# A change to a kernel

A Trainium2 kernel in Tile for eight cores. Each change is traced through the code before it is run; then its result is given, and at the end why.

## The inputs

From the reference program:

~~~python
D_MODEL = 1024
BATCH = 1
SEQ = 512
DEPTH = 2
N_MIXERS = 2
SSM_GROUP = 16
SSM_GROUPS = D_MODEL // SSM_GROUP
SSM_STATE = 64
CONV_WIDTH = 3
FFN_HIDDEN = ((8 * D_MODEL + 3 * 256 - 1) // (3 * 256)) * 256
N_SSM_LAYERS = (DEPTH + 1) // 2
N_CONV_LAYERS = DEPTH // 2
RMS_EPS = 1e-6
DT_MIN = 1e-3
DT_MAX = 1e-1
kernel_name = "hybrid_s5_shortconv_adaln"
~~~

The reference program's inputs, by name, type and shape, before any split over the cores:

~~~text
x: bfloat16 [1, 512, 1024]
c: bfloat16 [1, 1024]
norm1_g: bfloat16 [2, 1024]
norm2_g: bfloat16 [2, 1024]
w_ada: bfloat16 [2, 1024, 6144]
b_ada: bfloat16 [2, 6144]
ssm_a_re: bfloat16 [1, 64, 64]
ssm_a_im: bfloat16 [1, 64, 64]
ssm_log_step: bfloat16 [1, 64]
ssm_b_re: bfloat16 [1, 64, 64, 16]
ssm_b_im: bfloat16 [1, 64, 64, 16]
ssm_c_re: bfloat16 [1, 64, 16, 64]
ssm_c_im: bfloat16 [1, 64, 16, 64]
ssm_d: bfloat16 [1, 1024]
ssm_w_out: bfloat16 [1, 1024, 2048]
conv_w_in: bfloat16 [1, 1024, 3072]
conv_w: bfloat16 [1, 3, 1024]
conv_w_out: bfloat16 [1, 1024, 1024]
w_ffn_in: bfloat16 [2, 1024, 5632]
w_ffn_out: bfloat16 [2, 2816, 1024]
final_g: bfloat16 [1024]
~~~

## The kernel

This version passes the check below.

~~~python
from contextlib import ExitStack
import concourse.bass as bass
from concourse import mybir
F32 = mybir.dt.float32
BF16 = mybir.dt.bfloat16
AF = mybir.ActivationFunctionType
ALU = mybir.AluOpType
D = 1024
L = 512
H = 2
TH = L // H
FS = 352
FT = (128, 128, 96)
T = 8
NC = L // T
CH = NC // H
MAGIC = 12582912.0
TWO_PI = 6.283185307179586
C1 = 6.28125
C2 = 0.0019350051879882812
C3 = TWO_PI - C1 - C2
EPS = 1e-6
def input_shard_spec():
    c = ("core_a", "core_b", "hbm")
    return {
        "conv_w_out": (None, None, c),
        "w_ffn_out": (None, None, c),
        "ssm_a_re": (None, c, None),
        "ssm_a_im": (None, c, None),
        "ssm_log_step": (None, c),
        "ssm_b_re": (None, c, None, None),
        "ssm_b_im": (None, c, None, None),
        "ssm_c_re": (None, c, None, None),
        "ssm_c_im": (None, c, None, None),
        "ssm_d": (None, c),
        "conv_w": (None, None, c),
        "norm1_g": (None, c),
        "norm2_g": (None, c),
        "final_g": (c,),
    }
def kernel(tc, ins, outs):
    nc = tc.nc
    out = outs[0]
    v, s, g, te, sy = nc.vector, nc.scalar, nc.gpsimd, nc.tensor, nc.sync
    pid = sy.partition_id()
    own = pid * 128
    pid_g = g.partition_id()
    pid_s = s.partition_id()
    with (
        tc.sbuf_pool(name="const", bufs=1) as cp,
        tc.sbuf_pool(name="wts", bufs=1) as wp,
        tc.sbuf_pool(name="xch", bufs=1) as xp,
        tc.psum_pool(name="ps", bufs=8) as pp,
        ExitStack() as stack,
        tc.manual_schedule(),
    ):
        ep_cm = tc.sbuf_pool(name="early", bufs=1)
        ep = ep_cm.__enter__()
        def psum(shape, dt=F32, name="ps"):
            return pp.tile(shape, dt, name=name, tag="ps")
        ident_f = cp.tile([128, 128], F32, name="ident_f")
        ident = cp.tile([128, 128], BF16, name="ident")
        ones_f = cp.tile([128, 128], F32, name="ones_f")
        ones_b = cp.tile([128, 1], BF16, name="ones_b")
        mhalf = cp.tile([128, 4], F32, name="mhalf")
        mult = cp.tile([128, 74], F32, name="mult")
        BS = ep.tile([128, 2, 9, 4, 2, 16], BF16, name="BS")
        CC = ep.tile([128, 2, 9, 4, 2, 16], BF16, name="CC")
        KB = ep.tile([128, 8, 128], BF16, name="KB")
        U32 = mybir.dt.uint32
        v.memset(ones_f[:], 1.0)
        g.affine_select(out=ident_f[:], in_=ones_f[:], pattern=[[1, 128]], compare_op=ALU.is_equal,
                        fill=0.0, base=0, channel_multiplier=-1)
        g.iota(mult[:, 0:9], pattern=[[1, 9]], base=0, channel_multiplier=0, allow_small_or_imprecise_dtypes=True)
        g.iota(mult[:, 10:74], pattern=[[8, 64]], base=0, channel_multiplier=0, allow_small_or_imprecise_dtypes=True)
        v.memset(mult[:, 9:10], 0.5)
        v.memset(ones_b[:], 1.0)
        v.memset(mhalf[:], -0.5)
        eps_c = cp.tile([128, 1], F32, name="eps_c")
        v.memset(eps_c[:], EPS)
        v.memset(BS[:].rearrange("p a b c d e -> p (a b c d e)").bitcast(U32), 0)
        v.tensor_copy(out=ident[:], in_=ident_f[:])
        v.memset(CC[:].rearrange("p a b c d e -> p (a b c d e)").bitcast(U32), 0)
        warm = cp.tile([128, 1], F32, name="warm")
        s.activation(out=warm[:], in_=ones_f[:, 0:1], func=AF.Exp)
        rowsC = cp.tile([8, 128], BF16, name="rowsC")
        rowsA = cp.tile([14, 128], BF16, name="rowsA")
        rowsD = cp.tile([7, 128], BF16, name="rowsD")
        rowsB = cp.tile([12, 128], BF16, name="rowsB")
        ls42 = cp.tile([4, 2], BF16, name="ls42")
        xo = wp.tile([128, 4, 128], BF16, name="xo")
        Bri = cp.tile([128, 2, 4, 16], BF16, name="Bri")
        Cin = ep.tile([128, 2, 64], BF16, name="Cin")
        wada = wp.tile([128, 2, 6, 8, 128], BF16, name="wada")
        xv = ins["x"][0].rearrange("(t p) d -> p t d", p=128)
        adav = ins["w_ada"].rearrange("l (k p) (m c) -> p l m k c", p=128, m=6)
        def load_ada(l, m, after=False):
            if after:
                g.memset(wada[:, l, m, 0, 0:1], 0.0)
            sy.dma_start(out=wada[:, l, m], in_=adav[:, l, m, :, bass.ds(own, 128)])
        s.dma_start(out=xo[:], in_=xv[:, :, bass.ds(pid_s * 128, 128)])
        sy.dma_start(out=ls42[:], in_=ins["ssm_log_step"][0].rearrange("(q e) -> q e", e=2))
        sy.dma_start(out=rowsB[4:8, :], in_=ins["ssm_a_re"][0].rearrange("(q e) p -> q (e p)", e=2))
        sy.dma_start(out=rowsB[8:12, :], in_=ins["ssm_a_im"][0].rearrange("(q e) p -> q (e p)", e=2))
        s.dma_start(out=rowsC[:], in_=ins["c"].rearrange("o (k p) -> (o k) p", p=128))
        s.dma_start(out=Bri[:, 0], in_=ins["ssm_b_re"][0].rearrange("(q e) p h -> (e p) q h", e=2))
        s.dma_start(out=Bri[:, 1], in_=ins["ssm_b_im"][0].rearrange("(q e) p h -> (e p) q h", e=2))
        load_ada(0, 0)
        for r, nm in enumerate(("ssm_c_re", "ssm_c_im")):
            g.dma_start(out=Cin[:, r, :], in_=ins[nm][0].rearrange("g h p -> (g h) p"))
        g.dma_start(
            out=rowsA[0:12, :],
            in_=ins["b_ada"].rearrange("l (m c) -> (l m) c", m=6)[:, bass.ds(pid_g * 128, 128)],
        )
        g.dma_start(out=rowsA[12:14, :], in_=ins["norm1_g"][:, :])
        g.memset(KB[:].rearrange("p a b -> p (a b)").bitcast(U32), 0)
        wglu = wp.tile([128, 8, 2, 128], BF16, name="wglu")
        gv = ins["ssm_w_out"][0].rearrange("(k p) (m c) -> p k m c", p=128, m=2)
        wfi = [wp.tile([128, 8, 2, FS], BF16, name="wfi0"), None]
        wfo = [wp.tile([128, 8, 3, 128], BF16, name="wfo0"), None]
        wci = wp.tile([128, 8, 3, 128], BF16, name="wci")
        wco = wp.tile([128, 8, 128], BF16, name="wco")
        def load_fi(l, m, after=False, ks=(0, 4)):
            fv = ins["w_ffn_in"][l].rearrange("(k p) (m c) -> p k m c", p=128, m=2)
            for k in ks:
                if after:
                    g.memset(wfi[l][:, k, m, 0:1], 0.0)
                sy.dma_start(out=wfi[l][:, k : k + 4, m, :], in_=fv[:, k : k + 4, m, bass.ds(pid * FS, FS)])
        def load_fo(l, kt, after=False):
            r = FT[kt]
            if after:
                g.memset(wfo[l][0:r, 0, kt, 0:1], 0.0)
            ov = ins["w_ffn_out"][l].rearrange("(r f) c -> f r c", r=8)
            sy.dma_start(out=wfo[l][0:r, :, kt, :], in_=ov[kt * 128 : kt * 128 + r])
        cvv = ins["conv_w_in"][0].rearrange("(k p) (m c) -> p k m c", p=128, m=3)
        def load_ci(m):
            g.memset(wci[:, 0, m, 0:1], 0.0)
            sy.dma_start(out=wci[:, :, m, :], in_=cvv[:, :, m, bass.ds(own, 128)])
        def load_co():
            g.memset(wco[:, 0, 0:1], 0.0)
            sy.dma_start(out=wco[:], in_=ins["conv_w_out"][0].rearrange("(k p) c -> p k c", p=128))
        FW = 128 + 2
        src, dst, names = {}, {}, []
        def xbuf(n, ss, ds_, dt, share=None, ssrc=None):
            names.append(n)
            src[n] = ssrc if ssrc is not None else xp.tile(ss, dt, name=f"s_{n}")
            dst[n] = dst[share] if share else xp.tile(ds_, dt, name=f"d_{n}")
        xbuf("s0", [128, 4], [128, 8, 4], F32)
        xbuf("md0", [128, 1], [128, 8, 1], F32)
        xbuf("md1", [128, 2], [128, 8, 2], F32)
        for h in range(H):
            for n, sh in (("y", None), ("x1", None), ("x2", None), ("cv", "y"), ("x3", "x1")):
                xbuf(f"{n}{h}", [128, TH], [128, 8, TH], BF16, share=sh and f"{sh}{h}")
            for i in range(1, 4):
                xbuf(f"s{i}{h}", [128, 2], [128, 8, 2], F32)
            for l in range(2):
                for i in range(3):
                    xbuf(f"a{l}{i}{h}", [FT[i], TH], [FT[i], 8, TH], BF16, share=f"a0{i}{h}" if l else None)
            xbuf(f"fin{h}", [128, FW], [128, 8, FW], F32)
        uniq = list({id(t): t for t in dst.values()}.values())
        with tc.collective(replica_groups=[list(range(8))], sems=len(names),
                           shared_outs=[t[:] for t in uniq]) as cc:
            sem = dict(zip(names, cc.sems))
            def send(n):
                inc = cc.remote_dma_broadcast_einops(dst[n][:], src[n][:], remote_sem=sem[n], repeat="R p f -> S p R f")
                cc.wait_inc(sem[n], inc, acquire=[dst[n][:]])
            def t4(name, shape=(128, 4), dt=F32):
                return cp.tile(list(shape), dt, name=name)
            v.tensor_copy(out=rowsB[0:4, :].rearrange("q (e p) -> q e p", e=2),
                          in_=ls42[:].unsqueeze(2).to_broadcast([4, 2, 64]))
            psB = psum([128, 12], BF16)
            te.transpose(psB[:], rowsB[:], ident[0:12, 0:12])
            ssq = src["s0"]
            junk = ep.tile([128, 128], BF16, name="junk")
            for t in range(4):
                s.activation(out=junk[:], in_=xo[:, t], func=AF.Square, accum_out=ssq[:, t : t + 1])
            send("s0")
            load_ada(0, 1, after=True)
            g.dma_start(out=rowsD[0:2, :], in_=ins["norm2_g"][:, :])
            g.dma_start(out=rowsD[2:3, :], in_=ins["ssm_d"][:, :])
            g.dma_start(out=rowsD[3:6, :], in_=ins["conv_w"][0])
            g.dma_start(out=rowsD[6:7, :], in_=ins["final_g"].rearrange("(o c) -> o c", o=1))
            for m in (2, 4, 3, 5):
                load_ada(0, m)
            for m in (1, 0):
                sy.dma_start(out=wglu[:, :, m, :], in_=gv[:, :, m, bass.ds(own, 128)])
            for m in range(2):
                load_fi(0, m)
            load_fo(0, 0)
            dt = t4("dt")
            s.activation(out=dt[:], in_=psB[:, 0:4], func=AF.Exp)
            lri = t4("lri", (128, 3, 4))
            v.tensor_scalar_min(out=lri[:, 0], in0=psB[:, 4:8], scalar1=-1e-4)
            v.tensor_scalar_mul(out=lri[:, 1], in0=psB[:, 8:12], scalar1=1.0 / TWO_PI)
            v.tensor_copy(out=lri[:, 2], in_=psB[:, 8:12])
            psC = psum([128, 8], BF16)
            te.transpose(psC[:], rowsC[:], ident[0:8, 0:8])
            tc8, hc8 = t4("tc8", (128, 8)), t4("hc8", (128, 8))
            cact = t4("cact", (128, 8), BF16)
            sqd, den, lrid = t4("sqd", (128, 3, 4)), t4("den"), t4("lrid", (128, 2, 4))
            v.tensor_tensor(out=sqd[:], in0=lri[:], in1=lri[:], op=ALU.mult)
            v.tensor_tensor(out=den[:], in0=sqd[:, 0], in1=sqd[:, 2], op=ALU.add)
            xt = t4("xt", (128, 2, 4))
            v.tensor_tensor(out=xt[:], in0=lri[:, 0:2], in1=dt[:].unsqueeze(1).to_broadcast([128, 2, 4]), op=ALU.mult)
            xx, th = xt[:, 0], xt[:, 1]
            v.reciprocal(out=den[:], in_=den[:])
            kk, rn = t4("kk"), t4("rn")
            v.tensor_scalar_add(out=kk[:], in0=th, scalar1=MAGIC)
            earg = t4("earg", (128, 4, 9))
            v.tensor_tensor(out=earg[:], in0=mult[:, 0:9].unsqueeze(1).to_broadcast([128, 4, 9]),
                            in1=xx.unsqueeze(2).to_broadcast([128, 4, 9]), op=ALU.mult)
            tnh, mag = t4("tnh"), t4("mag", (128, 4, 9))
            s.activation(out=tnh[:], in_=xx, func=AF.Tanh, scale=0.5)
            s.activation(out=mag[:], in_=earg[:], func=AF.Exp)
            s.activation(out=tc8[:], in_=psC[:], func=AF.Tanh, scale=0.5)
            s.activation(out=hc8[:], in_=psC[:], func=AF.Copy, scale=0.5)
            v.scalar_tensor_tensor(out=rn[:], in0=kk[:], scalar=-MAGIC, in1=th, op0=ALU.add, op1=ALU.subtract)
            v.tensor_tensor(out=lrid[:], in0=lri[:, 0:3:2], in1=den[:].unsqueeze(1).to_broadcast([128, 2, 4]), op=ALU.mult)
            def turns(n, m0, name, fill=(None, None, None)):
                ang = ep.tile([128, 2, 4, n], F32, name=f"ang{name}")
                rnd = ep.tile([128, 2, 4, n], F32, name=f"rnd{name}")
                v.tensor_tensor(out=ang[:, 0], in0=mult[:, m0 : m0 + n].unsqueeze(1).to_broadcast([128, 4, n]),
                                in1=rn[:].unsqueeze(2).to_broadcast([128, 4, n]), op=ALU.mult)
                fill[0] and fill[0]()
                v.tensor_scalar_add(out=ang[:, 1], in0=ang[:, 0], scalar1=-0.25)
                fill[1] and fill[1]()
                v.tensor_scalar_add(out=rnd[:], in0=ang[:], scalar1=MAGIC)
                fill[2] and fill[2]()
                v.scalar_tensor_tensor(out=ang[:], in0=rnd[:], scalar=-MAGIC, in1=ang[:], op0=ALU.add, op1=ALU.subtract)
                return ang
            WB, Bb = t4("WB", (128, 2, 4, 16)), t4("Bb", (128, 2, 4, 16))
            m1, m2 = t4("m1", (128, 2, 4, 16)), t4("m2", (128, 2, 4, 16))
            def qb(a):
                return a.unsqueeze(1).unsqueeze(3).to_broadcast([128, 2, 4, 16])
            om, am0, ss = t4("om"), t4("am0"), t4("ss")
            def fill0():
                v.tensor_scalar(out=om[:], in0=tnh[:], scalar1=-1.0, scalar2=1.0, op0=ALU.mult, op1=ALU.add)
                v.tensor_tensor(out=m1[:], in0=Bri[:], in1=qb(lrid[:, 0]), op=ALU.mult)
            def fill1():
                v.reciprocal(out=om[:], in_=om[:])
                v.tensor_tensor(out=m2[:], in0=Bri[:], in1=qb(lrid[:, 1]), op=ALU.mult)
            def fill2():
                v.scalar_tensor_tensor(out=om[:], in0=tnh[:], scalar=2.0, in1=om[:], op0=ALU.mult, op1=ALU.mult)
                v.scalar_tensor_tensor(out=cact[:], in0=tc8[:], scalar=1.0, in1=hc8[:], op0=ALU.add, op1=ALU.mult)
            ang1 = turns(10, 0, "1", (fill0, fill1, fill2))
            trig1 = t4("trig1", (128, 2, 4, 10))
            s.activation(out=trig1[:], in_=ang1[:], func=AF.Sin, scale=6.283185)
            v.tensor_tensor(out=WB[:, 0], in0=m1[:, 0], in1=m2[:, 1], op=ALU.add)
            v.tensor_tensor(out=WB[:, 1], in0=m1[:, 1], in1=m2[:, 0], op=ALU.subtract)
            ang2 = turns(64, 10, "2")
            A = t4("A", (128, 2, 4, 9))
            v.tensor_tensor(out=am0[:], in0=om[:], in1=trig1[:, 1, :, 1], op=ALU.mult)
            v.tensor_tensor(out=ss[:], in0=trig1[:, 0, :, 9], in1=trig1[:, 0, :, 9], op=ALU.mult)
            v.tensor_tensor(out=A[:], in0=trig1[:, :, :, 0:9],
                            in1=mag[:].unsqueeze(1).to_broadcast([128, 2, 4, 9]), op=ALU.mult)
            Aim, Are = A[:, 0], A[:, 1]
            v.scalar_tensor_tensor(out=am0[:], in0=ss[:], scalar=-2.0, in1=am0[:], op0=ALU.mult, op1=ALU.add)
            v.tensor_tensor(out=m2[:], in0=WB[:], in1=qb(Aim[:, :, 1]), op=ALU.mult)
            v.tensor_tensor(out=m1[:], in0=WB[:], in1=qb(am0[:]), op=ALU.mult)
            v.tensor_tensor(out=Bb[:, 0], in0=m1[:, 0], in1=m2[:, 1], op=ALU.subtract)
            v.tensor_tensor(out=Bb[:, 1], in0=m1[:, 1], in1=m2[:, 0], op=ALU.add)
            rs0 = t4("rs0")
            p1 = ep.tile([128, 8, 4, 16], F32, name="p1")
            p2 = ep.tile([128, 8, 4, 16], F32, name="p2")
            p3 = ep.tile([128, 8, 4, 16], F32, name="p3")
            p4 = ep.tile([128, 8, 4, 16], F32, name="p4")
            def bpow(a):
                return a[:, :, 0:8].rearrange("p q j -> p j q").unsqueeze(3).to_broadcast([128, 8, 4, 16])
            def bb(r):
                return Bb[:, r].unsqueeze(1).to_broadcast([128, 8, 4, 16])
            EH = [slice(0, 64), slice(64, 128)]
            g.tensor_tensor(out=p4[:], in0=bb(1), in1=bpow(Are), op=ALU.mult)
            g.tensor_tensor(out=p3[:], in0=bb(0), in1=bpow(Aim), op=ALU.mult)
            v.tensor_tensor(out=p1[:], in0=bb(0), in1=bpow(Are), op=ALU.mult)
            v.tensor_tensor(out=p2[:], in0=bb(1), in1=bpow(Aim), op=ALU.mult)
            v.reduce_sum(out=rs0[:], in_=dst["s0"][:].rearrange("p r t -> p t r"), axis=mybir.AxisListType.X)
            v.tensor_scalar(out=rs0[:], in0=rs0[:], scalar1=1.0 / D, scalar2=EPS, op0=ALU.mult, op1=ALU.add)
            g.tensor_tensor(out=rs0[:], in0=rs0[:], in1=mhalf[:], op=ALU.pow)
            for e, ps_ in enumerate(EH):
                v.tensor_tensor(out=BS[ps_, 0, 0:8, :, e, :], in0=p1[ps_], in1=p2[ps_], op=ALU.subtract)
            for e, ps_ in enumerate(EH):
                v.tensor_tensor(out=BS[ps_, 1, 0:8, :, e, :], in0=p3[ps_], in1=p4[ps_], op=ALU.add)
            psA = psum([128, 14], BF16)
            te.transpose(psA[:], rowsA[:], ident[0:14, 0:14])
            colA = t4("colA", (128, 21))
            s.copy(out=colA[:, 0:14], in_=psA[:])
            mods = t4("mods", (128, 12))
            def ada(l, m):
                i = l * 6 + m
                pm = psum([128, 1])
                for k in range(8):
                    te.matmul(pm[:], lhsT=wada[:, l, m, k, :], rhs=cact[:, k : k + 1], start=(k == 0), stop=(k == 7))
                s.activation(out=mods[:, i : i + 1], in_=pm[:], func=AF.Identity, bias=colA[:, i : i + 1])
            def mod(l, m):
                return mods[:, l * 6 + m : l * 6 + m + 1]
            def aff(dst, l, m, gcol):
                gc = colA[:, gcol : gcol + 1]
                s.activation(out=dst, in_=mod(l, m), func=AF.Identity, scale=gc, bias=gc)
            ada(0, 0)
            ada(0, 1)
            a0 = t4("a0", (128, 1))
            aff(a0[:], 0, 1, 12)
            psD = psum([128, 7], BF16)
            te.transpose(psD[:], rowsD[:], ident[0:7, 0:7])
            s.copy(out=colA[:, 14:21], in_=psD[:])
            CT = t4("CT", (128, 2, 4, 16))
            Cin2 = ep.tile([128, 2, 2, 64], BF16, name="Cin2")
            s.copy(out=Cin2[:], in_=Cin[:].unsqueeze(2).to_broadcast([128, 2, 2, 64]))
            for r in range(2):
                pc = psum([128, 128], BF16)
                te.transpose(pc[:], Cin2[:, r].rearrange("p e c -> p (e c)"), ident[:])
                for e, ps_ in enumerate(EH):
                    s.copy(out=CT[ps_, r], in_=pc[ps_].rearrange("p (q e h) -> p q e h", q=4, e=2)[:, :, e, :])
            trig2 = ep.tile([128, 2, 4, 64], F32, name="trig2")
            s.activation(out=trig2[:], in_=ang2[:], func=AF.Sin, scale=6.283185)
            cosT, sinT = trig2[:, 1], trig2[:, 0]
            rho = ep.tile([128, 2, 4, NC], F32, name="rho")
            s.copy(out=rho[:], in_=mag[:, :, 8].unsqueeze(1).unsqueeze(3).to_broadcast([128, 2, 4, NC]))
            v.memset(rho[:, :, :, 0:1], 0.0)
            xs = t4("xs", (128, 4, 128), BF16)
            px = psum([128, 4, 128], BF16)
            for t in range(4):
                v.tensor_scalar_mul(out=xs[:, t], in0=xo[:, t], scalar1=rs0[:, t : t + 1])
                te.transpose(px[:, t, :], xs[:, t], ident[:])
            hT = ep.tile([128, T, NC], BF16, name="hT")
            s.activation(out=hT[:], in_=px[:].rearrange("p a b -> p (a b)").rearrange("p (c t) -> p t c", t=T),
                         func=AF.Identity, scale=a0[:], bias=mod(0, 0))
            BT = ep.tile([128, 2, 8, 128], BF16, name="BT")
            for r in range(2):
                for j0 in range(0, 8, 4):
                    pt = psum([128, 4, 128], BF16)
                    for j in range(4):
                        te.transpose(pt[:, j, :], BS[:, r, j0 + j].rearrange("p a b c -> p (a b c)"), ident[:])
                    s.copy(out=BT[:, r, j0 : j0 + 4, :], in_=pt[:])
            def cpow(a):
                return a.rearrange("p q j -> p j q").unsqueeze(3).to_broadcast([128, 9, 4, 16])
            def cb(r):
                return CT[:, r].unsqueeze(1).to_broadcast([128, 9, 4, 16])
            c1, c2, c3, c4 = (ep.tile([128, 9, 4, 16], F32, name=f"cc{i}") for i in range(4))
            nAre = t4("nAre", (128, 4, 9))
            v.tensor_scalar_mul(out=nAre[:], in0=Are, scalar1=-1.0)
            g.tensor_tensor(out=c3[:], in0=cb(1), in1=cpow(nAre[:]), op=ALU.mult)
            g.tensor_tensor(out=c4[:], in0=cb(0), in1=cpow(Aim), op=ALU.mult)
            v.tensor_tensor(out=c1[:], in0=cb(0), in1=cpow(Are), op=ALU.mult)
            v.tensor_tensor(out=c2[:], in0=cb(1), in1=cpow(Aim), op=ALU.mult)
            for e, ps_ in enumerate(EH):
                v.tensor_tensor(out=CC[ps_, 0, :, :, e, :], in0=c1[ps_], in1=c2[ps_], op=ALU.subtract)
                g.tensor_tensor(out=CC[ps_, 1, :, :, e, :], in0=c3[ps_], in1=c4[ps_], op=ALU.subtract)
            T1 = ep.tile([128, 2, 4, NC], F32, name="T1", tag="p1")
            T2 = ep.tile([128, 2, 4, NC], F32, name="T2", tag="p2")
            Sq = [psum([128, 2, NC]) for _ in range(4)]
            for q in range(4):
                for r in range(2):
                    qs = slice(32 * q, 32 * q + 32)
                    for t in range(T):
                        te.matmul(Sq[q][:, r, :], lhsT=BT[qs, r, T - 1 - t, :], rhs=hT[qs, t, :],
                                  start=(t == 0), stop=(t == T - 1))
            for q in range(4):
                v.tensor_tensor(out=T1[:, :, q], in0=Sq[q][:], in1=cosT[:, q].unsqueeze(1).to_broadcast([128, 2, NC]), op=ALU.mult)
                v.tensor_tensor(out=T2[:, :, q], in0=Sq[q][:], in1=sinT[:, q].unsqueeze(1).to_broadcast([128, 2, NC]), op=ALU.mult)
            pk = psum([128, 8, 32], F32)
            for q in range(4):
                for r in range(2):
                    te.matmul(pk[32 * q : 32 * q + 32], lhsT=BS[:, r, 0, q].rearrange("p a b -> p (a b)"),
                              rhs=CC[:, r, 0:8, q].rearrange("p j a b -> p j (a b)"), start=(r == 0), stop=(r == 1))
            dgd = t4("dgd", (128, 128), BF16)
            s.activation(out=dgd[:], in_=ident_f[:], func=AF.Copy, scale=colA[:, 16:17])
            for q in range(4):
                qs = slice(32 * q, 32 * q + 32)
                s.copy(out=KB[qs, :, qs], in_=pk[qs])
            W = ep.tile([128, 2, 4, NC], F32, name="W", tag="p3")
            v.tensor_tensor(out=W[:, 0], in0=T1[:, 0], in1=T2[:, 1], op=ALU.add)
            v.tensor_tensor(out=W[:, 1], in0=T1[:, 1], in1=T2[:, 0], op=ALU.subtract)
            V = ep.tile([128, 2, 4, NC], F32, name="V", tag="p4")
            v.tensor_tensor_scan(out=V[:].rearrange("p a b c -> p (a b c)"), data0=rho[:].rearrange("p a b c -> p (a b c)"),
                                 data1=W[:].rearrange("p a b c -> p (a b c)"), initial=0.0, op0=ALU.mult, op1=ALU.add)
            Y = psum([128, T, NC])
            for j in range(T):
                te.matmul(Y[:, j:T, :], lhsT=KB[:, j, :], rhs=hT[:, 0 : T - j, :], start=(j == 0), stop=False,
                          skip_group_check=True)
            te.matmul(Y[:], lhsT=dgd[:], rhs=hT[:], start=False, stop=False, skip_group_check=True)
            for m in (2, 4, 3, 5):
                ada(0, m)
            s.activation(out=warm[:], in_=ones_f[:, 0:1], func=AF.Gelu_apprx_tanh)
            X = ep.tile([128, 2, 4, NC + 1], BF16, name="X")
            v.memset(X[:, :, :, 0:1], 0.0)
            U1 = ep.tile([128, 2, 4, NC], F32, name="U1", tag="p1")
            U2 = ep.tile([128, 2, 4, NC], F32, name="U2", tag="p2")
            for h in range(H):
                cs = slice(h * CH, (h + 1) * CH)
                xs_ = slice(1 + h * CH, 1 + (h + 1) * CH)
                cbt = cosT[:, :, cs].unsqueeze(1).to_broadcast([128, 2, 4, CH])
                sbt = sinT[:, :, cs].unsqueeze(1).to_broadcast([128, 2, 4, CH])
                v.tensor_tensor(out=U1[:, :, :, cs], in0=V[:, :, :, cs], in1=cbt, op=ALU.mult)
                v.tensor_tensor(out=U2[:, :, :, cs], in0=V[:, :, :, cs], in1=sbt, op=ALU.mult)
                v.tensor_tensor(out=X[:, 0, :, xs_], in0=U1[:, 0, :, cs], in1=U2[:, 1, :, cs], op=ALU.subtract)
                v.tensor_tensor(out=X[:, 1, :, xs_], in0=U1[:, 1, :, cs], in1=U2[:, 0, :, cs], op=ALU.add)
                for q in range(4):
                    qs = slice(32 * q, 32 * q + 32)
                    for t in range(T):
                        for r in range(2):
                            te.matmul(Y[qs, t, cs], lhsT=CC[:, r, t + 1, q].rearrange("p a b -> p (a b)"),
                                      rhs=X[:, r, q, cs], start=False, stop=True, skip_group_check=True)
                s.activation(out=src[f"y{h}"][:].rearrange("p (c t) -> p t c", t=T), in_=Y[:, :, cs],
                             func=AF.Gelu_apprx_tanh)
                send(f"y{h}")
            xr = [cp.tile([128, L], F32, name=f"xr{i}") for i in range(4)]
            px2 = psum([128, 4, 128], BF16)
            for t in range(4):
                te.transpose(px2[:, t, :], xo[:, t], ident[:])
            s.copy(out=xr[0][:], in_=px2[:].rearrange("p a b -> p (a b)"))
            s.activation(out=warm[:], in_=ones_f[:, 0:1], func=AF.Silu)
            ep_cm.__exit__(None, None, None)
            kp = stack.enter_context(tc.sbuf_pool(name="work", bufs=2, reuse_waits="tile"))
            wl = stack.enter_context(tc.sbuf_pool(name="late", bufs=1, reuse_waits="tile"))
            wfi[1] = wl.tile([128, 8, 2, FS], BF16, name="wfi1")
            wfo[1] = wl.tile([128, 8, 3, 128], BF16, name="wfo1")
            norms = ((0, 4, 3, 14), (1, 1, 0, 13), (1, 4, 3, 15))
            g1h = cp.tile([128, 1], F32, name="g1h")
            gates = (g1h[:], mod(0, 5), mod(1, 2))
            av = cp.tile([128, 3], F32, name="av")
            gav = cp.tile([128, 3], F32, name="gav")
            shb = cp.tile([128, 3, 8], BF16, name="shb")
            xa_ = [cp.tile([128, L], F32, name=f"xa{i}") for i in range(2)]
            def norm_gain(i):
                l, ms, mb, gc = norms[i]
                aff(av[:, i : i + 1], l, ms, gc)
                s.activation(out=gav[:, i : i + 1], in_=av[:, i : i + 1], func=AF.Copy, scale=gates[i])
            def prescale(i):
                s.activation(out=xa_[i % 2][:], in_=xr[i][:], func=AF.Copy, scale=av[:, i : i + 1])
            s.copy(out=src["md0"][:], in_=mod(0, 3))
            send("md0")
            s.activation(out=g1h[:], in_=mod(0, 2), func=AF.Copy, scale=0.5)
            norm_gain(0)
            prescale(0)
            load_fo(0, 1, after=True)
            load_fo(0, 2)
            load_ada(1, 1)
            def bias_of(w, ni, cols, b):
                pb = psum([128, len(cols)])
                v.memset(pb[:], 0.0)
                for i, (m, c0, cn) in enumerate(cols):
                    for k in range(8):
                        te.matmul(pb[0:cn, i : i + 1], lhsT=w[:, k, m, c0 : c0 + cn], rhs=shb[:, ni, k : k + 1],
                                  start=(k == 0), stop=(k == 7), skip_group_check=True)
                v.tensor_copy(out=b[:], in_=pb[:])
            fcols = [(m, 128 * i, FT[i]) for i in range(3) for m in range(2)]
            bf = [None, None]
            def heat(n):
                ph = psum([128, 512], F32, name="ph")
                for _ in range(n):
                    te.matmul(ph[:], lhsT=ident[:], rhs=wglu[:, 0:2].rearrange("p a b c -> p (a b c)"), start=True, stop=True)
            def rms_cols(sname):
                rs = kp.tile([128, 2], F32, name="rs")
                v.reduce_sum(out=rs[:], in_=dst[sname][:].rearrange("p r t -> p t r"), axis=mybir.AxisListType.X)
                v.tensor_scalar(out=rs[:], in0=rs[:], scalar1=1.0 / D, scalar2=EPS, op0=ALU.mult, op1=ALU.add)
                g.tensor_tensor(out=rs[:], in0=rs[:], in1=mhalf[:, 0:2], op=ALU.pow)
                return rs
            def rms_diag(rs):
                dg = kp.tile([128, 2, 128], F32, name="dg")
                v.tensor_tensor(out=dg[:], in0=ident_f[:].unsqueeze(1).to_broadcast([128, 2, 128]),
                                in1=rs[:].unsqueeze(2).to_broadcast([128, 2, 128]), op=ALU.mult)
                return dg
            def rms_rows(dg):
                pr = psum([128, TH])
                te.matmul(pr[:], lhsT=ones_f[:], rhs=dg[:].rearrange("p a b -> p (a b)"), start=True, stop=True)
                rb = kp.tile([128, TH], F32, name="rb")
                s.copy(out=rb[:], in_=pr[:])
                return rb
            def mm8(w, xa, c0, cn, m):
                p = psum([128, TH])
                for k in range(8):
                    te.matmul(p[0:cn], lhsT=w[:, k, m, c0 : c0 + cn], rhs=xa[:, k, :], start=(k == 0), stop=(k == 7))
                return p
            def ffn_in(l, h, xname, dg, b, hooks=()):
                xa = dst[xname]
                rb = None
                hooks = dict(hooks)
                def hook(k):
                    if k in hooks:
                        hooks[k]()
                for i in range(3):
                    n = FT[i]
                    pg = mm8(wfi[l], xa, 128 * i, n, 0)
                    hook(2 * i)
                    pu = mm8(wfi[l], xa, 128 * i, n, 1)
                    hook(2 * i + 1)
                    if rb is None:
                        rb = rms_rows(dg() if callable(dg) else dg)
                    an = f"a{l}{i}{h}"
                    tg = kp.tile([128, TH], F32, name="tg")
                    v.tensor_tensor(out=tg[0:n], in0=pg[0:n], in1=rb[0:n], op=ALU.mult)
                    sg = kp.tile([128, TH], F32, name="sg")
                    s.activation(out=sg[0:n], in_=tg[0:n], func=AF.Silu, bias=b[0:n, 2 * i : 2 * i + 1])
                    tu = kp.tile([128, TH], F32, name="tu")
                    v.tensor_tensor(out=tu[0:n], in0=pu[0:n], in1=rb[0:n], op=ALU.mult)
                    hook(20 + i)
                    v.scalar_tensor_tensor(out=src[an][:], in0=tu[0:n], scalar=b[0:n, 2 * i + 1 : 2 * i + 2],
                                           in1=sg[0:n], op0=ALU.add, op1=ALU.mult)
                    send(an)
                    hook(10 + i)
            def residual(i, pz, h):
                hs = slice(h * TH, (h + 1) * TH)
                xn, sn = f"x{i + 1}{h}", f"s{i + 1}{h}"
                xb = xa_[i % 2]
                v.scalar_tensor_tensor(out=src[xn][:], in0=pz, scalar=gav[:, i : i + 1], in1=xb[:, hs], op0=ALU.mult, op1=ALU.add)
                send(xn)
                v.scalar_tensor_tensor(out=xr[i + 1][:, hs], in0=pz, scalar=gates[i], in1=xr[i][:, hs], op0=ALU.mult, op1=ALU.add)
                sq = kp.tile([128, TH], BF16, name="sq")
                s.activation(out=sq[:], in_=xr[i + 1][:, hs], func=AF.Square)
                def stat():
                    pst = psum([128, 2])
                    for t in range(2):
                        te.matmul(pst[:, t : t + 1], lhsT=sq[:, t * 128 : t * 128 + 128], rhs=ones_b[:], start=True, stop=True)
                    s.copy(out=src[sn][:], in_=pst[:])
                    send(sn)
                return stat
            stats = []
            pgv = []
            heat(7)
            for h in range(H):
                ya = dst[f"y{h}"]
                pg = mm8(wglu, ya, 0, 128, 1)
                pv = mm8(wglu, ya, 0, 128, 0)
                tg = kp.tile([128, TH], F32, name="tg")
                s.activation(out=tg[:], in_=pg[:], func=AF.Tanh, scale=0.5)
                mix = kp.tile([128, TH], F32, name="mix")
                v.scalar_tensor_tensor(out=mix[:], in0=tg[:], scalar=1.0, in1=pv[:], op0=ALU.add, op1=ALU.mult)
                stats.append(residual(0, mix[:], h))
            stats[0]()
            heat(5)
            v.tensor_copy(out=shb[:, 0], in_=dst["md0"][:, :, 0])
            box = {}
            bf[0] = cp.tile([128, 6], F32, name="bf0")
            def pre0():
                box["rs0"] = rms_cols("s10")
                stats[1]()
                bias_of(wfi[0], 0, fcols, bf[0])
            def pre1():
                box["dg0"] = rms_diag(box["rs0"])
                for m in range(3):
                    load_ci(m)
            def next_cols(sname):
                def f():
                    box["rs1"] = rms_cols(sname)
                return f
            def next_diag():
                box["dg1"] = rms_diag(box["rs1"])
            ffn_in(0, 0, "x10", lambda: box["dg0"], bf[0],
                   [(0, pre0), (1, pre1), (10, next_cols("s11")), (11, next_diag), (12, lambda: load_ada(1, 0, after=True))])
            ffn_in(0, 1, "x11", lambda: box["dg1"], bf[0])
            load_ada(1, 3, after=True)
            ada(1, 1)
            norm_gain(1)
            prescale(1)
            stats = []
            for h in range(H):
                po = psum([128, TH])
                for i in range(3):
                    for r in range(8):
                        te.matmul(po[:], lhsT=wfo[0][0 : FT[i], r, i, :], rhs=dst[f"a0{i}{h}"][:, r, :],
                                  start=(i == 0 and r == 0), stop=(i == 2 and r == 7))
                    if h == 1 and i == 0:
                        stats[0]()
                stats.append(residual(1, po[:], h))
                if h == 0:
                    load_ada(1, 4, after=True)
                    ada(1, 0)
                    ada(1, 3)
                    s.copy(out=src["md1"][:, 0:1], in_=mod(1, 0))
                    s.copy(out=src["md1"][:, 1:2], in_=mod(1, 3))
                    send("md1")
            load_ada(1, 2, after=True)
            load_co()
            load_fi(1, 0)
            bc = cp.tile([128, 3], F32, name="bc")
            dgw = cp.tile([128, 3, 128], BF16, name="dgw")
            for j in range(3):
                v.tensor_scalar_mul(out=dgw[:, j], in0=ident_f[:], scalar1=colA[:, 17 + j : 18 + j])
            cvb = cp.tile([128, L + 2], BF16, name="cvb")
            v.memset(cvb[:, 0:2], 0.0)
            def conv_gate(h, pcg, pvv, rb):
                tcg = kp.tile([128, TH], F32, name="tg")
                v.tensor_tensor(out=tcg[:], in0=pcg[:], in1=rb[:], op=ALU.mult)
                scg = kp.tile([128, TH], F32, name="sg")
                s.activation(out=scg[:], in_=tcg[:], func=AF.Identity, bias=bc[:, 1:2])
                tv = kp.tile([128, TH], F32, name="tu")
                v.tensor_tensor(out=tv[:], in0=pvv[:], in1=rb[:], op=ALU.mult)
                v.scalar_tensor_tensor(out=cvb[:, 2 + h * TH : 2 + (h + 1) * TH], in0=tv[:], scalar=bc[:, 2:3],
                                       in1=scg[:], op0=ALU.add, op1=ALU.mult)
            def conv_out(h, pbg, rb):
                pcv = psum([128, TH])
                for j in range(3):
                    te.matmul(pcv[:], lhsT=dgw[:, j], rhs=cvb[:, h * TH + j : h * TH + j + TH], start=(j == 0), stop=(j == 2))
                tb = kp.tile([128, TH], F32, name="mix")
                v.tensor_tensor(out=tb[:], in0=pbg[:], in1=rb[:], op=ALU.mult)
                v.scalar_tensor_tensor(out=src[f"cv{h}"][:], in0=tb[:], scalar=bc[:, 0:1], in1=pcv[:],
                                       op0=ALU.add, op1=ALU.mult)
                send(f"cv{h}")
            xa, xb_ = dst["x20"], dst["x21"]
            heat(4)
            pcg = mm8(wci, xa, 0, 128, 1)
            rsA = rms_cols("s20")
            stats[1]()
            pvv = mm8(wci, xa, 0, 128, 2)
            v.tensor_copy(out=shb[:, 1:3].rearrange("p i r -> p r i"), in_=dst["md1"][:])
            bias_of(wci, 1, [(m, 0, 128) for m in range(3)], bc)
            dgA = rms_diag(rsA)
            pbg = mm8(wci, xa, 0, 128, 0)
            rb = rms_rows(dgA)
            conv_gate(0, pcg, pvv, rb)
            rsB = rms_cols("s21")
            pcg1 = mm8(wci, xb_, 0, 128, 1)
            conv_out(0, pbg, rb)
            load_fi(1, 1, after=True)
            dgB = rms_diag(rsB)
            pvv1 = mm8(wci, xb_, 0, 128, 2)
            rb1 = rms_rows(dgB)
            pbg1 = mm8(wci, xb_, 0, 128, 0)
            conv_gate(1, pcg1, pvv1, rb1)
            ada(1, 4)
            ada(1, 2)
            norm_gain(2)
            prescale(2)
            conv_out(1, pbg1, rb1)
            load_ada(1, 5, after=True)
            for kt in range(3):
                load_fo(1, kt)
            grow = cp.tile([128, 2, 128], F32, name="grow")
            def last_rows():
                ada(1, 5)
                dgg = kp.tile([128, 2, 128], F32, name="dg")
                for j, col in enumerate((mod(1, 5), colA[:, 20:21])):
                    v.tensor_scalar_mul(out=dgg[:, j], in0=ident_f[:], scalar1=col)
                pgr = psum([128, 256])
                te.matmul(pgr[:], lhsT=ones_f[:], rhs=dgg[:].rearrange("p a b -> p (a b)"), start=True, stop=True)
                s.copy(out=grow[:].rearrange("p a b -> p (a b)"), in_=pgr[:])
            def fold_out(i):
                n = FT[i]
                v.tensor_tensor(out=wfo[1][0:n, :, i, :], in0=wfo[1][0:n, :, i, :],
                                in1=grow[0:n, 0].unsqueeze(1).to_broadcast([n, 8, 128]), op=ALU.mult)
            stats = []
            bf[1] = cp.tile([128, 6], F32, name="bf1")
            bias_of(wfi[1], 2, fcols, bf[1])
            heat(1)
            for h in range(H):
                ca = dst[f"cv{h}"]
                po = psum([128, TH])
                for k in range(8):
                    te.matmul(po[:], lhsT=wco[:, k], rhs=ca[:, k, :], start=(k == 0), stop=(k == 7))
                stats.append(residual(2, po[:], h))
                if h == 0:
                    heat(2)
                    stats[0]()
                    heat(2)
            heat(3)
            def pre0():
                box["rs0"] = rms_cols("s30")
                stats[1]()
            def pre1():
                box["dg0"] = rms_diag(box["rs0"])
            ffn_in(1, 0, "x30", lambda: box["dg0"], bf[1],
                   [(0, pre0), (1, pre1), (2, last_rows), (10, next_cols("s31")), (11, next_diag), (12, lambda: fold_out(0))])
            ffn_in(1, 1, "x31", lambda: box["dg1"], bf[1], [(20, lambda: fold_out(1)), (11, lambda: fold_out(2))])
            root = cp.tile([128, 2], F32, name="root")
            s.activation(out=root[:, 0:1], in_=ones_f[:, 0:1], func=AF.Sqrt)
            for h in range(H):
                po = [psum([128, 128]) for _ in range(2)]
                for t in range(2):
                    ts = slice(h * TH + t * 128, h * TH + t * 128 + 128)
                    te.matmul(po[t][:], lhsT=xr[3][:, ts], rhs=ident_f[:], start=True, stop=False, skip_group_check=True)
                for i in range(3):
                    for t in range(2):
                        for r in range(8):
                            te.matmul(po[t][:], lhsT=dst[f"a1{i}{h}"][:, r, t * 128 : t * 128 + 128],
                                      rhs=wfo[1][0 : FT[i], r, i, :], start=False, stop=(i == 2 and r == 7),
                                      skip_group_check=True)
                fs = src[f"fin{h}"]
                q4 = kp.tile([128, 128], BF16, name="q4")
                for t in range(2):
                    s.activation(out=q4[:], in_=po[t][:], func=AF.Square, accum_out=fs[:, 128 + t : 129 + t])
                    v.tensor_tensor(out=fs[:, 64 * t : 64 * t + 64].bitcast(BF16), in0=po[t][:], in1=grow[:, 1], op=ALU.mult)
                send(f"fin{h}")
            for h in range(H):
                fd = dst[f"fin{h}"]
                tot = kp.tile([128, 2], F32, name="tot")
                v.reduce_sum(out=tot[:], in_=fd[:, :, 128:130].rearrange("p r t -> p t r"),
                             axis=mybir.AxisListType.X)
                s.activation(out=tot[:], in_=tot[:], func=AF.Sqrt, scale=1.0 / D, bias=eps_c[:])
                v.reciprocal(out=tot[:], in_=tot[:])
                for t in range(2):
                    ot = kp.tile([128, 8, 128], BF16, name="ot")
                    zin = fd[:, :, t * 64 : t * 64 + 64].bitcast(BF16)
                    r0 = h * TH + t * 128
                    v.tensor_scalar_mul(out=ot[:], in0=zin, scalar1=tot[:, t : t + 1])
                    (sy if t == 0 else s).dma_start(out=out[0, r0 : r0 + 128, :], in_=ot[:].rearrange("p a b -> p (a b)"))
~~~

## The check

Each version is built for the chip and then run in the instruction-level simulator with its race detector on. The run must end, and the outputs must be finite and agree with the reference within bounds. A version can fail by a data race, a semaphore race, a deadlock, NaN or inf, wrong values, a read of memory that it has not written, or a refusal by the build. The simulator fills memory that was never written with NaN and refuses most reads of bytes that still belong to an earlier tile. Tile gives a tile its slot at its first write; tiles of one tag take their slots in the order in which the code first writes them, while other ready work may be reordered; a deadlock over slots is found when the kernel is built.

## Change 1, to the kernel above

~~~diff
--- before.py
+++ after.py
@@ -42,10 +42,6 @@
     nc = tc.nc
     out = outs[0]
     v, s, g, te, sy = nc.vector, nc.scalar, nc.gpsimd, nc.tensor, nc.sync
-    pid = sy.partition_id()
-    own = pid * 128
-    pid_g = g.partition_id()
-    pid_s = s.partition_id()
     with (
         tc.sbuf_pool(name="const", bufs=1) as cp,
         tc.sbuf_pool(name="wts", bufs=1) as wp,
@@ -98,21 +94,29 @@
             if after:
                 g.memset(wada[:, l, m, 0, 0:1], 0.0)
             sy.dma_start(out=wada[:, l, m], in_=adav[:, l, m, :, bass.ds(own, 128)])
-        s.dma_start(out=xo[:], in_=xv[:, :, bass.ds(pid_s * 128, 128)])
         sy.dma_start(out=ls42[:], in_=ins["ssm_log_step"][0].rearrange("(q e) -> q e", e=2))
         sy.dma_start(out=rowsB[4:8, :], in_=ins["ssm_a_re"][0].rearrange("(q e) p -> q (e p)", e=2))
         sy.dma_start(out=rowsB[8:12, :], in_=ins["ssm_a_im"][0].rearrange("(q e) p -> q (e p)", e=2))
         s.dma_start(out=rowsC[:], in_=ins["c"].rearrange("o (k p) -> (o k) p", p=128))
         s.dma_start(out=Bri[:, 0], in_=ins["ssm_b_re"][0].rearrange("(q e) p h -> (e p) q h", e=2))
         s.dma_start(out=Bri[:, 1], in_=ins["ssm_b_im"][0].rearrange("(q e) p h -> (e p) q h", e=2))
+        pid_s = s.partition_id()
+        s.dma_start(out=xo[:], in_=xv[:, :, bass.ds(pid_s * 128, 128)])
+        pid = sy.partition_id()
+        own = pid * 128
         load_ada(0, 0)
         for r, nm in enumerate(("ssm_c_re", "ssm_c_im")):
             g.dma_start(out=Cin[:, r, :], in_=ins[nm][0].rearrange("g h p -> (g h) p"))
+        pid_g = g.partition_id()
         g.dma_start(
             out=rowsA[0:12, :],
             in_=ins["b_ada"].rearrange("l (m c) -> (l m) c", m=6)[:, bass.ds(pid_g * 128, 128)],
         )
         g.dma_start(out=rowsA[12:14, :], in_=ins["norm1_g"][:, :])
+        g.dma_start(out=rowsD[0:2, :], in_=ins["norm2_g"][:, :])
+        g.dma_start(out=rowsD[2:3, :], in_=ins["ssm_d"][:, :])
+        g.dma_start(out=rowsD[3:6, :], in_=ins["conv_w"][0])
+        g.dma_start(out=rowsD[6:7, :], in_=ins["final_g"].rearrange("(o c) -> o c", o=1))
         g.memset(KB[:].rearrange("p a b -> p (a b)").bitcast(U32), 0)
         wglu = wp.tile([128, 8, 2, 128], BF16, name="wglu")
         gv = ins["ssm_w_out"][0].rearrange("(k p) (m c) -> p k m c", p=128, m=2)
@@ -170,23 +174,6 @@
                           in_=ls42[:].unsqueeze(2).to_broadcast([4, 2, 64]))
             psB = psum([128, 12], BF16)
             te.transpose(psB[:], rowsB[:], ident[0:12, 0:12])
-            ssq = src["s0"]
-            junk = ep.tile([128, 128], BF16, name="junk")
-            for t in range(4):
-                s.activation(out=junk[:], in_=xo[:, t], func=AF.Square, accum_out=ssq[:, t : t + 1])
-            send("s0")
-            load_ada(0, 1, after=True)
-            g.dma_start(out=rowsD[0:2, :], in_=ins["norm2_g"][:, :])
-            g.dma_start(out=rowsD[2:3, :], in_=ins["ssm_d"][:, :])
-            g.dma_start(out=rowsD[3:6, :], in_=ins["conv_w"][0])
-            g.dma_start(out=rowsD[6:7, :], in_=ins["final_g"].rearrange("(o c) -> o c", o=1))
-            for m in (2, 4, 3, 5):
-                load_ada(0, m)
-            for m in (1, 0):
-                sy.dma_start(out=wglu[:, :, m, :], in_=gv[:, :, m, bass.ds(own, 128)])
-            for m in range(2):
-                load_fi(0, m)
-            load_fo(0, 0)
             dt = t4("dt")
             s.activation(out=dt[:], in_=psB[:, 0:4], func=AF.Exp)
             lri = t4("lri", (128, 3, 4))
@@ -245,6 +232,19 @@
             ang1 = turns(10, 0, "1", (fill0, fill1, fill2))
             trig1 = t4("trig1", (128, 2, 4, 10))
             s.activation(out=trig1[:], in_=ang1[:], func=AF.Sin, scale=6.283185)
+            ssq = src["s0"]
+            junk = ep.tile([128, 128], BF16, name="junk")
+            for t in range(4):
+                s.activation(out=junk[:], in_=xo[:, t], func=AF.Square, accum_out=ssq[:, t : t + 1])
+            send("s0")
+            load_ada(0, 1, after=True)
+            for m in (2, 4, 3, 5):
+                load_ada(0, m)
+            for m in (1, 0):
+                sy.dma_start(out=wglu[:, :, m, :], in_=gv[:, :, m, bass.ds(own, 128)])
+            for m in range(2):
+                load_fi(0, m)
+            load_fo(0, 0)
             v.tensor_tensor(out=WB[:, 0], in0=m1[:, 0], in1=m2[:, 1], op=ALU.add)
             v.tensor_tensor(out=WB[:, 1], in0=m1[:, 1], in1=m2[:, 0], op=ALU.subtract)
             ang2 = turns(64, 10, "2")
@@ -280,6 +280,10 @@
                 v.tensor_tensor(out=BS[ps_, 0, 0:8, :, e, :], in0=p1[ps_], in1=p2[ps_], op=ALU.subtract)
             for e, ps_ in enumerate(EH):
                 v.tensor_tensor(out=BS[ps_, 1, 0:8, :, e, :], in0=p3[ps_], in1=p4[ps_], op=ALU.add)
+            def heat0(n):
+                ph = psum([128, 512], F32, name="ph")
+                for _ in range(n):
+                    te.matmul(ph[:], lhsT=ident[:], rhs=xo[:].rearrange("p a b -> p (a b)"), start=True, stop=True)
             psA = psum([128, 14], BF16)
             te.transpose(psA[:], rowsA[:], ident[0:14, 0:14])
             colA = t4("colA", (128, 21))
@@ -316,7 +320,15 @@
             cosT, sinT = trig2[:, 1], trig2[:, 0]
             rho = ep.tile([128, 2, 4, NC], F32, name="rho")
             s.copy(out=rho[:], in_=mag[:, :, 8].unsqueeze(1).unsqueeze(3).to_broadcast([128, 2, 4, NC]))
-            v.memset(rho[:, :, :, 0:1], 0.0)
+            heat0(7)
+            BT = ep.tile([128, 2, 8, 128], BF16, name="BT")
+            def transposed(r, engines):
+                for j0, eng in zip(range(0, 8, 4), engines):
+                    pt = psum([128, 4, 128], BF16)
+                    for j in range(4):
+                        te.transpose(pt[:, j, :], BS[:, r, j0 + j].rearrange("p a b c -> p (a b c)"), ident[:])
+                    (v.tensor_copy if eng is v else s.copy)(out=BT[:, r, j0 : j0 + 4, :], in_=pt[:])
+            transposed(0, (s, s))
             xs = t4("xs", (128, 4, 128), BF16)
             px = psum([128, 4, 128], BF16)
             for t in range(4):
@@ -325,13 +337,7 @@
             hT = ep.tile([128, T, NC], BF16, name="hT")
             s.activation(out=hT[:], in_=px[:].rearrange("p a b -> p (a b)").rearrange("p (c t) -> p t c", t=T),
                          func=AF.Identity, scale=a0[:], bias=mod(0, 0))
-            BT = ep.tile([128, 2, 8, 128], BF16, name="BT")
-            for r in range(2):
-                for j0 in range(0, 8, 4):
-                    pt = psum([128, 4, 128], BF16)
-                    for j in range(4):
-                        te.transpose(pt[:, j, :], BS[:, r, j0 + j].rearrange("p a b c -> p (a b c)"), ident[:])
-                    s.copy(out=BT[:, r, j0 : j0 + 4, :], in_=pt[:])
+            transposed(1, (s, v))
             def cpow(a):
                 return a.rearrange("p q j -> p j q").unsqueeze(3).to_broadcast([128, 9, 4, 16])
             def cb(r):
@@ -348,16 +354,21 @@
                 g.tensor_tensor(out=CC[ps_, 1, :, :, e, :], in0=c3[ps_], in1=c4[ps_], op=ALU.subtract)
             T1 = ep.tile([128, 2, 4, NC], F32, name="T1", tag="p1")
             T2 = ep.tile([128, 2, 4, NC], F32, name="T2", tag="p2")
-            Sq = [psum([128, 2, NC]) for _ in range(4)]
-            for q in range(4):
-                for r in range(2):
+            for q0 in (0, 2):
+                Sq = psum([128, 2, 2, NC])
+                for qq in range(2):
+                    q = q0 + qq
                     qs = slice(32 * q, 32 * q + 32)
-                    for t in range(T):
-                        te.matmul(Sq[q][:, r, :], lhsT=BT[qs, r, T - 1 - t, :], rhs=hT[qs, t, :],
-                                  start=(t == 0), stop=(t == T - 1))
-            for q in range(4):
-                v.tensor_tensor(out=T1[:, :, q], in0=Sq[q][:], in1=cosT[:, q].unsqueeze(1).to_broadcast([128, 2, NC]), op=ALU.mult)
-                v.tensor_tensor(out=T2[:, :, q], in0=Sq[q][:], in1=sinT[:, q].unsqueeze(1).to_broadcast([128, 2, NC]), op=ALU.mult)
+                    for r in range(2):
+                        for t in range(T):
+                            te.matmul(Sq[:, qq, r, :], lhsT=BT[qs, r, T - 1 - t, :], rhs=hT[qs, t, :],
+                                      start=(t == 0), stop=(t == T - 1), skip_group_check=True)
+                for tt, tab in ((T1, cosT), (T2, sinT)):
+                    v.tensor_tensor(out=tt[:, :, q0 : q0 + 2], in0=Sq[:].rearrange("p q r c -> p r q c"),
+                                    in1=tab[:, q0 : q0 + 2].unsqueeze(1).to_broadcast([128, 2, 2, NC]), op=ALU.mult)
+            for m in (2, 4, 3, 5):
+                ada(0, m)
+            heat0(3)
             pk = psum([128, 8, 32], F32)
             for q in range(4):
                 for r in range(2):
@@ -368,6 +379,7 @@
             for q in range(4):
                 qs = slice(32 * q, 32 * q + 32)
                 s.copy(out=KB[qs, :, qs], in_=pk[qs])
+            v.memset(rho[:, :, :, 0:1], 0.0)
             W = ep.tile([128, 2, 4, NC], F32, name="W", tag="p3")
             v.tensor_tensor(out=W[:, 0], in0=T1[:, 0], in1=T2[:, 1], op=ALU.add)
             v.tensor_tensor(out=W[:, 1], in0=T1[:, 1], in1=T2[:, 0], op=ALU.subtract)
@@ -379,8 +391,6 @@
                 te.matmul(Y[:, j:T, :], lhsT=KB[:, j, :], rhs=hT[:, 0 : T - j, :], start=(j == 0), stop=False,
                           skip_group_check=True)
             te.matmul(Y[:], lhsT=dgd[:], rhs=hT[:], start=False, stop=False, skip_group_check=True)
-            for m in (2, 4, 3, 5):
-                ada(0, m)
             s.activation(out=warm[:], in_=ones_f[:, 0:1], func=AF.Gelu_apprx_tanh)
             X = ep.tile([128, 2, 4, NC + 1], BF16, name="X")
             v.memset(X[:, :, :, 0:1], 0.0)
~~~

### Trace

1. Hunks in diff order.
 - The `partition_id()` reads move from the top to just before each engine's first use.
 - The `xo` load goes behind the `Bri` loads.
 - The four `rowsD` loads move before the collective.
 - The `s0` squares, `send("s0")` and the weight loads move after `trig1`.
 - `heat0` is new (PSUM tag `ps`).
 - `v.memset(rho...)` moves to just before `W`.
 - `BT` is filled by `transposed(r, engines)`, once before `xs` and once after `hT`, with one copy on the Vector engine.
 - `Sq` goes from four tiles `[128, 2, NC]` to two of `[128, 2, 2, NC]`.
 - `ada(0, m)` for m in (2, 4, 3, 5) moves before `pk`, followed by `heat0(3)`.

2. Are the moved names bound before use? `load_ada` reads `own` from the enclosing scope when it is called. `own = pid * 128` stands just above `load_ada(0, 0)`, the first call. `load_fi` reads `pid` later still. `pid_s` and `pid_g` each precede their one DMA, on the same engine. Binding is sound.

3. `rowsD` is declared in `cp` before the first DMA block, and rows 0:2, 2:3, 3:6 and 6:7 cover all seven. Its reader `te.transpose(psD[:], rowsD[:], ...)` comes later, and the dependency tracker orders it after the DMAs. Nothing is left unwritten.

4. Can the late `send("s0")` starve `rs0`? The reader `v.reduce_sum(out=rs0[:], in_=dst["s0"]...)` still stands below the send. The squares read `xo`, whose load is issued earlier, and write all four columns of `ssq`. No instruction between `trig1` and the send needs `dst["s0"]`, so no cross-core cycle forms. `junk` is written only, on one engine. The same-order walk on the Scalar queue is `trig1`, squares, then later copies. `load_ada(0, 1, after=True)` and the m loop precede every `ada`.

5. `heat0`: `rhs=xo[:]` flattened is 4·128 = 512 bf16 columns, and the output is 512 fp32 = 2048 bytes, exactly one bank. `xo` is loaded and `ident` written before. Each repetition has `start=True, stop=True`, and nothing reads `ph`, so its slot is free once the matmuls end. The array is full height here.

6. `rho`: `s.copy` writes all of it, then `v.memset(rho[:, :, :, 0:1], 0.0)` follows in program order and precedes `tensor_tensor_scan`. The scan sees zeros at each of the eight segment starts.

7. `transposed(0, (s, s))`: j0 = 0 fills `BT[:, 0, 0:4]`, j0 = 4 fills `BT[:, 0, 4:8]`. `transposed(1, (s, v))` fills r = 1 the same way, the last copy by `v.tensor_copy` from a bf16 PSUM tile to SBUF, and the Vector engine may read any dtype there. `BS` was zeroed and its blocks written earlier. The four transposes of one `pt` all use the full 128 rows.

8. PSUM slots: tag `ps` has eight. In this stretch `pt`, `px`, two `Sq`, four `pm`, `ph` and `pk` are each drained by instructions just after their writes. The four simultaneous `Sq` tiles shrink to two, so slot pressure drops. No allocation waits on a reader placed later behind it on the writer's engine.

9. The moved `ada` calls: `cact`, `wada[:, 0, m]` and `colA[:, 0:14]` all have earlier writers. `mods` columns 2 to 5 are read much later. They close.

10. `Sq` shapes: 2·2·64 fp32 = 1024 bytes, inside one 2 KiB bank. The Vector products read `Sq` as p r q c with steps 64, 128, 1, three free dimensions, and `tab[:, q0:q0+2]` broadcast over r in three. The kernel's `bpow` operand already has three free dimensions of that sort. `T1[:, :, 0:2]` then `T1[:, :, 2:4]` cover the tile. One PSUM input each. Shapes hold.

11. Accumulation bits in that bank: the order is (qq 0, r 0), (0, 1), (1, 0), (1, 1), each finishing eight matmuls before the next `start`. A start clears bits over the whole bank but not data, and no earlier column is added to again. Taken in program order, the numbers are right.

12. Which part of the array does each matmul use? `lhsT=BT[qs, r, T - 1 - t, :]` and `rhs=hT[qs, t, :]` with `qs = slice(32 * q, 32 * q + 32)`: contraction 32, starting at partition 32q. So q = 0 is row tile 0 and q = 1 row tile 32. Output `Sq[:, qq, r, :]` is all 128 partitions, 64 columns. Before, `Sq[q]` was a separate tile, so each row tile had its own bank.

13. Now trip q0 = 0 issues 16 matmuls from row tile 0 and then 16 from row tile 32 into one bank, on all four quadrants. Trip q0 = 2 does the same with row tiles 64 and 96. Does anything separate the sixteenth and seventeenth matmul? No instruction stands between them, and the only Vector reads follow both.

14. Does queue order suffice? The Trainium skill's PSUM page says different row tiles cannot access one bank at the same time, that software must keep them apart, and that such writes in one bank × quadrant were measured to raise a collision error at four or more columns (64 here). The TensorE page says matmuls start and end in program order, yet matmuls on distinct row groups run concurrently, about 4 ns apart. Order of starts therefore does not keep the two streams out of the bank together. Tile gives two TensorE instructions queue order only, which is enough except across row tiles. `skip_group_check=True` concerns accumulation groups, not this.

15. Any other place of the sort? `pk` uses full-height `BS[:, r, 0, q]` and column tiles 32q, disjoint quadrants. `Y` uses full-height `CC`. Neither mixes row tiles.

16. Weighing: names, moved loads, slots and shapes close. The one fault is the shared `Sq` bank, written by row tiles 0 and 32, then 64 and 96, with nothing ordering them. It sits on every schedule, since the adjacency is in the code's own TensorE order. What remains open is whether the check models row-tile concurrency; if not, the numbers come out right. The forecast is a PSUM bank conflict at the first `Sq` tile.

Verdict before the run: it fails with a data race (chance of passing: 30 in 100).

### Result

The version failed with a data race.

~~~text
concourse.bass_interp.WorkerRaceCondition: Worker process crashed during simulation: 1 (exit code 1), 2 (exit code 1), 3 (exit code 1), 4 (exit code 1), 5 (exit code 1), 6 (exit code 1), 7 (exit code 1)
Worker 1 raised bass_rust.PsumBankConflict: PSUM bank conflict (core 0): PE WRITE(ps_445) and the earlier PE WRITE(ps_445) both use PSUM bank 4, partitions 0-31, and nothing orders them: the earlier instruction is PE instruction #130 and engine PE is only synchronized with PE instructions through #98. PSUM collision: two Tensor Engine matmuls from different row tiles (stationary operands at SBUF partitions 0 and 32, tiling mode 32x128) write the same PSUM bank quadrant (partitions 0-127 and 0-127) without ordering. The PE array runs different row tiles of one tiling mode concurrently; on trn2  [cut]
Prior Instruction I-461 :  PE Matmult out=[dt.float32@ps_445_set+64:[[256, 128], [1, 64]]] in=[dt.bfloat16@hT_415_set+448:[[512, 32], [1, 64]], dt.bfloat16@BT_392_set+1024:[[2048, 32], [1, 128]]] start_tensor_calc=False stop_tensor_calc=True tile_size=(32, 128) tile_position=(0, 0) ldweights=False  layer=timed_kernel
Current Instruction I-462 :  PE Matmult out=[dt.float32@ps_445_set+128:[[256, 128], [1, 64]]] in=[dt.bfloat16@hT_415_set+16384:[[512, 32], [1, 64]], dt.bfloat16@BT_392_set+66432:[[2048, 32], [1, 128]]] start_tensor_calc=True stop_tensor_calc=False tile_size=(32, 128) tile_position=(32, 0) ldweights=False  layer=timed_kernel
Prior Instruction Traceback:
File "kernel.py", line 364, in kernel
te.matmul(Sq[:, qq, r, :], lhsT=BT[qs, r, T - 1 - t, :], rhs=hT[qs, t, :],
Current Instruction Traceback:
File "kernel.py", line 364, in tile_own_43f8efba
~~~

## Trying a fix

Steps 12 to 14 found this. The message names `ps_445`, bank 4: PE #130 (I-461) ends q = 0 at tile position (0, 0), and I-462 opens q = 1 at (32, 0), with synchronization only through #98. Each row tile needs its own bank, also for q = 2 and 3.

~~~diff
--- before.py
+++ after.py
@@ -356,5 +356,5 @@
             T2 = ep.tile([128, 2, 4, NC], F32, name="T2", tag="p2")
             for q0 in (0, 2):
-                Sq = psum([128, 2, 2, NC])
+                Sq = [psum([128, 2, NC]) for _ in range(2)]
                 for qq in range(2):
                     q = q0 + qq
@@ -362,9 +362,10 @@
                     for r in range(2):
                         for t in range(T):
-                            te.matmul(Sq[:, qq, r, :], lhsT=BT[qs, r, T - 1 - t, :], rhs=hT[qs, t, :],
-                                      start=(t == 0), stop=(t == T - 1), skip_group_check=True)
+                            te.matmul(Sq[qq][:, r, :], lhsT=BT[qs, r, T - 1 - t, :], rhs=hT[qs, t, :],
+                                      start=(t == 0), stop=(t == T - 1))
                 for tt, tab in ((T1, cosT), (T2, sinT)):
-                    v.tensor_tensor(out=tt[:, :, q0 : q0 + 2], in0=Sq[:].rearrange("p q r c -> p r q c"),
-                                    in1=tab[:, q0 : q0 + 2].unsqueeze(1).to_broadcast([128, 2, 2, NC]), op=ALU.mult)
+                    for qq in range(2):
+                        v.tensor_tensor(out=tt[:, :, q0 + qq], in0=Sq[qq][:],
+                                        in1=tab[:, q0 + qq].unsqueeze(1).to_broadcast([128, 2, NC]), op=ALU.mult)
             for m in (2, 4, 3, 5):
                 ada(0, m)
~~~

Two live tiles never share a bank, so q = 0 and 1, then 2 and 3, write apart. Each trip takes two of the eight `ps` slots, four over both trips as before the change, and the Vector products free them. Eight products cover `T1` and `T2` with the old shapes. The remaining risk is a fault in the moved loads, the late `send("s0")` or `heat0` that the first one hid; the trace found none, so a pass is likely. Chance of passing: 84 in 100.

The patched version passed the check.

The run confirms that one bank per row tile satisfies the check, with the moved loads, the late `send("s0")` and `heat0` kept; the patched version was not run on a chip. The patch cures the fault, for row tiles 64 and 96 too. It gives up two q per PSUM tile and the paired Vector products, now eight instead of four, but keeps the two trips. No hunk was tested alone.

## Why change 1 failed

The deciding rule is on the Trainium skill's PSUM page: different row tiles may not write one bank × quadrant at once, and software must order them. Before the change each q had its own live `Sq` tile, hence its own bank. A chip would be harmed too: the page reports error 1004 measured at four or more columns, and these matmuls write 64.

The trace in hindsight. The forecast was right, and steps 12 to 14 decided it. Step 8 has one false item: it lists `ph` among tiles "each drained by instructions just after their writes", but nothing reads `ph`; `heat0` only writes it, as step 5 says. The conclusion on slots does not depend on it. The doubt in step 16, whether the check models row-tile concurrency, is settled: it does. The failing run stopped before the second pair, row tiles 64 and 96 in the next `Sq`. The patched version gives those two their own banks as well, and it passed, so no fault of another kind was hidden behind the first.

To carry over. When a change packs several matmul outputs into one PSUM tile, check the start partition of each `lhsT`: outputs of different row tiles of one tiling mode sharing a bank and quadrant need an ordering beyond the TensorE queue, even in disjoint columns.
